# A change to a kernel

A Trainium2 kernel in raw Bass. Each change is traced through the code before it is run; then its result is given, and at the end why.

## The inputs

From the reference program:

~~~python
D_MODEL = 1024
BATCH = 1
SEQ = 1024
DEPTH = 2
DEC_BATCH = 1
DEC_SEQ = 32
PAST_LEN = 256
CHUNK = 64
Q_BLOCK = 128
N_A = (DEPTH + 1) // 2
N_B = DEPTH - N_A
PLE_DIM = 256
EPS = 1e-6
NEG = -1e30
H_A = 16
Q_RANK = 512
KV_RANK = 256
QK_NOPE = 64
QK_ROPE = 32
V_DIM = 64
ROPE_THETA = 10000.0
MLA_SCALE = (QK_NOPE + QK_ROPE) ** -0.5
H_B = 16
KV_H_B = 4
HD_B = 64
G_B = H_B // KV_H_B
FOX_SCALE = HD_B ** -0.5
FORGET_BIAS = 3.0
D_FF = ((8 * D_MODEL + 3 * 256 - 1) // (3 * 256)) * 256
kernel_name = "yoco_mla_fox_streaming_step"
_drawn_inputs = setup_inputs
def setup_inputs(seed: int = 0) -> dict:
    key = jax.random.key(seed)
    ks = iter(jax.random.split(key, 48))
    def nrm(shape, scale=1.0):
        return scale * jax.random.normal(next(ks), shape, jnp.float32)
    def gain(shape):
        return 1.0 + 0.05 * nrm(shape)
    d = D_MODEL
    return {
        "x_prompt": nrm((BATCH, SEQ, d)),
        "x_sample": nrm((DEC_BATCH, DEC_SEQ, d)),
        "p_prompt": nrm((DEPTH, BATCH, SEQ, PLE_DIM)),
        "p_sample": nrm((DEPTH, DEC_BATCH, DEC_SEQ, PLE_DIM)),
        "cache_ckv": nrm((N_A, DEC_BATCH, PAST_LEN, KV_RANK)),
        "cache_kr": nrm((N_A, DEC_BATCH, PAST_LEN, QK_ROPE)),
        "cache_k": nrm((DEC_BATCH, PAST_LEN, KV_H_B, HD_B)),
        "cache_v": nrm((DEC_BATCH, PAST_LEN, KV_H_B, HD_B)),
        "cache_logf": jax.nn.log_sigmoid(FORGET_BIAS + nrm((DEC_BATCH, PAST_LEN, H_B))),
        "w_dq": nrm((N_A, d, Q_RANK), d ** -0.5),
        "g_q": gain((N_A, Q_RANK)),
        "w_uq": nrm((N_A, Q_RANK, H_A * (QK_NOPE + QK_ROPE)), Q_RANK ** -0.5),
        "w_dkv": nrm((N_A, d, KV_RANK + QK_ROPE), d ** -0.5),
        "g_kv": gain((N_A, KV_RANK)),
        "w_uk": nrm((N_A, KV_RANK, H_A, QK_NOPE), KV_RANK ** -0.5),
        "w_uv": nrm((N_A, KV_RANK, H_A, V_DIM), KV_RANK ** -0.5),
        "w_oa": nrm((N_A, H_A * V_DIM, d), (H_A * V_DIM) ** -0.5),
        "g_shared": gain((d,)),
        "w_kb": nrm((d, KV_H_B * HD_B), d ** -0.5),
        "w_vb": nrm((d, KV_H_B * HD_B), d ** -0.5),
        "w_f": nrm((d, H_B), d ** -0.5),
        "b_f": FORGET_BIAS + 0.5 * nrm((H_B,)),
        "w_qb": nrm((N_B, d, H_B * HD_B), d ** -0.5),
        "w_ob": nrm((N_B, H_B * HD_B, d), (H_B * HD_B) ** -0.5),
        "g_mix_pre": gain((DEPTH, d)),
        "g_mix_post": gain((DEPTH, d)),
        "g_ffn_pre": gain((DEPTH, d)),
        "g_ffn_post": gain((DEPTH, d)),
        "w_gate": nrm((DEPTH, d, D_FF), d ** -0.5),
        "w_up": nrm((DEPTH, d, D_FF), d ** -0.5),
        "w_down": nrm((DEPTH, D_FF, d), D_FF ** -0.5),
        "w_ple": nrm((DEPTH, PLE_DIM, d), PLE_DIM ** -0.5),
        "g_ple_gate": gain((DEPTH, d)),
        "w_ple_gate": nrm((DEPTH, d, d), d ** -0.5),
        "g_ple_post": gain((DEPTH, d)),
    }
def setup_inputs(seed=0):
    import zlib
    import numpy as np
    out = dict(_drawn_inputs(seed))
    spreads = {}
    factors = {'g_ple_gate': 4.271}
    for name, (base, spread) in spreads.items():
        noise = np.random.default_rng([zlib.crc32(name.encode()), seed]).standard_normal(out[name].shape)
        drawn = base * np.exp(spread * noise) if base else spread * noise
        out[name] = __import__('jax').numpy.asarray(drawn.astype(out[name].dtype))
    for name, factor in factors.items():
        out[name] = (out[name] * factor).astype(out[name].dtype)
    return out
~~~

## The kernel

This version passes the check below. Parts that the changes do not touch are left out, as marked.

~~~python
from contextlib import ExitStack
import concourse.bass as bass
from concourse import mybir
F32 = mybir.dt.float32
F32R = mybir.dt.float32r
ACT = mybir.ActivationFunctionType
ALU = mybir.AluOpType
AX = mybir.AxisListType
P = 128
D = 1024
KD = D // P
SEQ, DEC, PAST = 1024, 32, 256
T = SEQ + DEC
TK = T + PAST
NB = 3
TB = T // NB
KB = 4
TKB = TK // KB
KT = (TK + P - 1) // P
H = 16
Q_RANK, KV_RANK, NOPE, ROPE, VD = 512, 256, 64, 32, 64
KVH, HD = 4, 64
# ... lines 23 to 37 left out
GAIN_AT = {name: 8 * i for i, name in enumerate(GAINS)}
# ... lines 39 to 44 left out
    first, used, gained, uses = {}, {}, {}, {}
    at, use, gain = 0, [0, 0, 0], [0, 0, 0]
    for name, n, g in LIN:
        first[name], used[name], gained[name] = at, list(use), list(gain)
# ... lines 49 to 57 left out
GROUPS = [("dq", 12), ("dkv", 6), ("kr", 3), ("uk", 8 * KB), ("uv", 2 * KT), ("uq", 48), ("oa", 24),
# ... lines 59 to 68 left out
         + [("s1", "kv", b) for b in range(NB)]
         + [(s, k, b) for s in ("s2", "s3", "s4", "s5", "s6") for k, b in CHAIN]
         + [("s7", "post", b) for b in range(NB)])
NORM_AT = {n: i for i, n in enumerate(NORMS)}
POST_GAIN = {"s2": "mix_post0", "s3": "ffn_post0", "s4": "ple_post0", "s5": "mix_post1",
             "s6": "ffn_post1", "s7": "ple_post1"}
ORDER = [7, 6, 0, 1, 5, 4, 2, 8, 3]
STEPS = len(ORDER)
# ... lines 77 to 83 stand in the diff
    _n = 3 if _i == 8 else _i + 1
    CHUNKS += [(_s, _i, _k, min(4, _n - _k)) for _k in range(0, _n, 4)]
HC = len(CHUNKS) // 2
KEYS = [(_i + 1) * P for _i in range(8)] + [DEC + PAST]
S_BANK = {7: 0, 6: 2, 0: 0, 1: 1, 5: 2, 4: 0, 2: 2, 8: 3, 3: 2}
PROB_AT = {_i: sum(KEYS[:_i]) for _i in range(9)}
OUT_PARTS = sorted([(4, 5, 6, 7), (8,), (0, 1, 2, 3)], key=lambda _t: max(ORDER.index(_i) for _i in _t))
OUT_AFTER = {max(_t, key=ORDER.index): _p for _p, _t in enumerate(OUT_PARTS)}
PART_OF = {_i: _p for _p, _t in enumerate(OUT_PARTS) for _i in _t}
def score_banks(s):
    i = ORDER[s % STEPS]
    return range(S_BANK[i], S_BANK[i] + (KEYS[i] + 511) // 512)
def banks_before(s):
    return next(t for t in range(s - 1, s - STEPS - 1, -1) if set(score_banks(t)) & set(score_banks(s)))
def part_needed(tile, hp):
    if tile != min(OUT_PARTS[PART_OF[tile]], key=ORDER.index):
        return None
    return (3 * hp + PART_OF[4] + 1 if tile == 8
            else 3 * (hp - 1) + (PART_OF[8] if tile > 3 else PART_OF[0]) + 1)
def chunk(c):
    s, i, k0, n = CHUNKS[c % (2 * HC)]
    last = k0 + n == (3 if i == 8 else i + 1)
    return s + c // (2 * HC) * PAIR, i, k0, n, last
def chunks_of(s):
    at = s // PAIR * 2 * HC
    return [at + c for c, x in enumerate(CHUNKS) if x[0] == s % PAIR]
def turn_slot(c):
    p = c % (2 * HC)
    whole = 2 * HC // TURN_SLOTS * TURN_SLOTS
    return p % TURN_SLOTS if p < whole else p - 2 * HC + TURN_SLOTS
# ... lines 114 to 131 left out
def build_program(nc, io):
    with ExitStack() as ctx:
        base = (nc.sbuf_base + 31) // 32 * 32
        end = nc.sbuf_usable_end
        def at(name, shape, dt, offset):
            n = 4
            for x in shape[1:]:
                n *= x
            n = (n + 31) // 32 * 32
            assert base + offset + n <= end, (name, base + offset + n - end)
            return nc.alloc_sbuf_tensor_at(name, shape, dt, offset=base + offset), offset + n
        res, o = at("residual", [P, KD, T], F32, 0)
        n_off = o
        nh, o = at("act_hi", [P, KD, T], F32R, o)
        nl, o = at("act_lo", [P, KD, T], F32R, o)
        cvh, _ = at("latent_hi", [P, 2, TK], F32R, n_off + 4 * T * 4)
        cvl, _ = at("latent_lo", [P, 2, TK], F32R, n_off + KD * T * 4 + 4 * T * 4)
# ... lines 149 to 157 left out
        top = o
# ... lines 159 to 170 left out
        assert o <= top
        cc, o = at("cached_latent", [P, 2, PAST], F32, scr + 4 * (2 * KD * TB + 4 * TB))
        krf, o = at("rope_key", [ROPE, T], F32, o)
        assert o <= top
        krt, _ = at("rope_table_k", [2 * ROPE, T], F32, scr - 4 * T)
# ... lines 176 to 180 left out
        assert o <= top
        hh, hl = (hh0, hh1), (hl0, hl1)
        pl, _ = at("ple_lo", [P, 2, T], F32R, scr)
        gt, _ = at("gate", [P, 2, TB], F32, norm_end)
        assert NORM_AT["s3", "pre", 2] % 2 == NORM_AT["s6", "pre", 2] % 2 == 0
        ph, o = at("ple_hi", [P, 2, T], F32R, scr + 4 * KD * TB)
        praw, o = at("ple_raw", [P, 2, T], F32, norm_end)
        assert o <= top
        yo = scr - 4 * KD * T
        fz, o = at("forget_z", [H, T], F32, yo)
        fe, o = at("forget_e", [H, T], F32, o)
        fu, o = at("forget_u", [H, T], F32, o)
        fl, o = at("forget_l", [H, T], F32, o)
        flog, o = at("forget_log", [H, TK], F32, o)
        fcum, o = at("forget_cum", [H, TK], F32, o)
        qh, o = at("q_hi", [P, 2, T], F32R, attn_off)
# ... lines 197 to 210 stand in the diff
        kraw, o = at("k_raw", [P, TK], F32, o)
        vraw, o = at("v_raw", [P, KT, VD], F32, o)
        assert o == attn_off
        ps = ctx.enter_context(nc.psum_tensor("ps", [P, 8, 512], F32))
        def sem(name):
            return ctx.enter_context(nc.semaphore(name))
        const_in = sem("const_in")
        ones_set = sem("ones_set")
        const_r = sem("const_r")
        x_in = [sem(f"x_in{b}") for b in range(NB)]
        w_raw = [sem(f"w_raw{s}") for s in range(3)]
        w_gain = [sem(f"w_gain{s}") for s in range(3)]
        w_hi = [sem(f"w_hi{s}") for s in range(3)]
        w_rdy = [sem(f"w_rdy{s}") for s in range(3)]
        lin_rd = sem("lin_rd")
        lin_ev = sem("lin_ev")
        n_sq, n_mm, n_rt = sem("norm_squares"), sem("norm_sum"), sem("norm_root")
        n_rs, n_ap, n_hi, n_done = sem("norm_rstd"), sem("norm_applied"), sem("norm_hi"), sem("norm_done")
        n_done_pool = sem("norm_done_pool")
        r_done = sem("residual_done")
        kv_raw = sem("kv_raw")
        tab_in, cache_in, p_in = sem("tab_in"), sem("cache_in"), sem("p_in")
        cc_hi, cc_lo = sem("cc_hi"), sem("cc_lo")
        kr_a, kr_done = sem("kr_products"), sem("kr_done")
        q_done = sem("q_done")
        st_out = [sem("st_out0"), sem("st_out1")]
        ckv_out, kr_out, lf_out, nck_out, y_out = (sem("ckv_out"), sem("kr_out"), sem("lf_out"),
                                                   sem("nck_out"), sem("y_out"))
        fg_rd, fu_rd, fd_rd = sem("ffn_gate_rd"), sem("ffn_up_rd"), sem("ffn_down_rd")
        f_sg, f_u, f_hi, f_lo, f_acc = (sem("ffn_silu"), sem("ffn_mul"), sem("ffn_hi_done"),
                                        sem("ffn_lo_done"), sem("ffn_acc"))
        p_hi, p_lo, g_mul = sem("ple_hi_done"), sem("ple_lo_done"), sem("gate_mul")
        fx_a, fx_v = sem("forget_act"), sem("forget_dve")
        at_raw, at_khi, at_split = sem("at_raw"), sem("at_split_hi"), sem("at_split")
        at_vraw, at_vhi, at_vsplit = sem("at_values_raw"), sem("at_values_hi"), sem("at_values_split")
        at_kr = sem("at_kr")
# ... lines 247 to 254 stand in the diff
            eng.drain().then_inc(fences[me], 1)
            for e, s in fences.items():
                if e != me:
                    eng.wait_ge(s, n)
        def rows_ready(key):
            k = NORM_AT[key]
            return (n_done_pool, POOL_COUNT[k]) if POOL_LOW[k] else (n_done, DVE_COUNT[k])
        def sum_bank(key):
# ... lines 263 to 266 left out
        def turned(c, buf):
            _, i, _, n, _ = chunk(c)
            v = ps[:, 4 + c % 2, :].rearrange("p (t q) -> p t q", q=P)
            if i < 8:
                return [(buf[:, turn_slot(c), 0:n, :], v[:, 0:n, :])]
            return [(buf[:, turn_slot(c), 0:2, 0:DEC], v[:, 0:2, 0:DEC]),
                    (buf[0:DEC, turn_slot(c), 2, 0:DEC], v[0:DEC, 2, 0:DEC])]
        def out_part(c, i, buf):
            _, tile, _, _, last = chunk(c)
            hp = c // HC
# ... lines 277 to 285 stand in the diff
        def is_out(c):
            return chunk(c)[4] and chunk(c)[1] in OUT_AFTER
        def head_parts(layer, parity):
            krows = NOPE if layer == 0 else HD + 1
# ... lines 290 to 297 stand in the diff
        @block.sync
        def _(sp):
            def load_unit(name, slot, use, unit):
                if not (isinstance(use, int) and use == 0):
                    sp.wait_ge(w_rdy[slot], use)
                sp.dma_start(wraw[:, slot, :], io["units"][unit]).then_inc(w_raw[slot], 16)
            def lin_load(name, j):
                slot, use, _ = USES[name, j]
# ... lines 306 to 320 left out
            for name in ("dkv", "kr"):
                for j in range(dict((n, c) for n, c, _ in LIN)[name]):
# ... lines 323 to 333 left out
            def store(slot, dst, src, waits, count=1):
                for s, v in waits:
                    sp.wait_ge(s, v)
                sp.dma_start(dst, src).then_inc(st_out[slot], 16)
# ... lines 338 to 343 left out
            for g in range(2 * KT):
                half, kt = g // KT, g % KT
                rows = min(P, TK - kt * P)
# ... lines 347 to 354 left out
            def attn_loads(layer, h, kv, after=None):
# ... lines 356 to 360 left out
                else:
                    sp.dma_start(kraw[0:HD, 0:T], io["kT_h"][kv]).then_inc(at_raw, 16)
                    sp.dma_start(kraw[0:HD, T:TK], io["ckT"][kv]).then_inc(at_raw, 16)
# ... lines 364 to 367 left out
                if layer == 0:
                    sp.dma_start(vraw[:, 0:KT - 1, :], io["vA_full"][h]).then_inc(at_vraw, 16)
                    sp.dma_start(vraw[0:TK % P, KT - 1, :], io["vA_last"][h]).then_inc(at_vraw, 16)
                else:
                    sp.dma_start(vraw[:, 0:8, :], io["v_full"][kv]).then_inc(at_vraw, 16)
                    sp.dma_start(vraw[0:DEC, 8, :], io["v_new"][kv]).then_inc(at_vraw, 16)
                    sp.dma_start(vraw[DEC:P, 8, :], io["cv0"][kv]).then_inc(at_vraw, 16)
                    sp.dma_start(vraw[:, 9, :], io["cv1"][kv]).then_inc(at_vraw, 16)
                    sp.dma_start(vraw[0:DEC, 10, :], io["cv2"][kv]).then_inc(at_vraw, 16)
# ... lines 377 to 383 left out
            sp.wait_ge(st_out[0], 16 * (4 + KT + 1))
            sp.wait_ge(st_out[1], 16 * (4 + KT))
            sp.wait_ge(kr_out, 16)
            for r in range(2):
                rows = slice(NOPE + r * ROPE, NOPE + (r + 1) * ROPE)
                sp.dma_start(kraw[rows, 0:T], io["kr_out"]).then_inc(at_kr, 16)
                sp.dma_start(kraw[rows, T:TK], io["ckrT"]).then_inc(at_kr, 16)
# ... lines 391 to 394 left out
            for s in range(2):
                sp.wait_ge(st_out[s], 16 * (4 + KT + 8))
# ... lines 397 to 434 left out
            sp.dma_start(flog[:, T:TK], io["clfT"]).then_inc(cache_in, 16)
# ... lines 436 to 438 left out
            for tt in range(9):
                rows = min(P, T - tt * P)
# ... lines 441 to 456 left out
            sp.wait_ge(st_out[0], 16 * (4 + KT + 8 + 1 + 5 + 1))
            sp.wait_ge(st_out[1], 16 * (4 + KT + 8 + 1 + 4))
# ... lines 459 to 463 left out
            for s in range(2):
                sp.wait_ge(st_out[s], 16 * (4 + KT + 8 + 1 + (5 - s) + 4))
# ... lines 466 to 482 left out
        def _(pool):
            LAST = {}
            def split(slot, use, gain, gained=None, free=None):
                raw = wraw[:, slot, :]
                pool.wait_ge(w_raw[slot], use * 16 + 16)
                if gain is not None:
                    g = gains[:, GAIN_AT[gain]:GAIN_AT[gain] + 8].unsqueeze(2).to_broadcast((P, 8, P))
                    raw8 = raw.rearrange("p (k m) -> p k m", k=8)
                    pool.tensor_tensor(raw8, raw8, g, ALU.mult).then_inc(w_gain[slot], 1)
# ... lines 492 to 494 left out
                pool.tensor_tensor(wh[:, slot, :], raw, ones[:, 0:1].to_broadcast((P, UW)), ALU.mult).then_inc(w_hi[slot], 1)
                pool.wait_ge(w_hi[slot], use + 1)
                pool.tensor_tensor(wl[:, slot, :], raw, wh[:, slot, :].bitcast(F32), ALU.subtract).then_inc(w_rdy[slot], 1)
# ... lines 498 to 516 left out
            def low(s, b):
# ... lines 518 to 520 left out
                pool.tensor_tensor(nl[:, :, c], y[:, :, c], nh[:, :, c].bitcast(F32), ALU.subtract).then_inc(n_done_pool, 1)
            def attn_split(layer, parity, h, first):
                rows, values = head_parts(layer, parity)
                for parts, raw_in, landed, used, per_head, half, done in (
# ... lines 525 to 530 left out
                    for hi, lo, raw, m, w in parts:
                        one = (ones[0:m, 0:1].to_broadcast((m, w)) if w else
                               ones[:, 0:1].unsqueeze(2).to_broadcast((P, KT - 1, VD)))
                        last = pool.tensor_tensor(hi, raw, one, ALU.mult)
                    last.then_inc(half, 1)
                    pool.wait_ge(half, h - layer)
                    for hi, lo, raw, m, w in parts:
                        last = pool.tensor_tensor(lo, raw, hi.bitcast(F32), ALU.subtract)
                    last.then_inc(done, 1)
# ... lines 540 to 597 left out
        def _(pe):
            def three(out, ah, al, bh, bl, first, last):
                nc.tensor.matmul(out, ah, bh, start=first, stop=False)
                nc.tensor.matmul(out, ah, bl, start=False, stop=False)
                return nc.tensor.matmul(out, al, bh, start=False, stop=last)
# ... lines 603 to 607 left out
            def lin_unit(g0, b0, slot, use, xh, xl, K, heads, M, blocks, first_waits=()):
                pe.wait_ge(w_rdy[slot], use + 1)
                n = 0
                for m in range(heads):
                    for b, (c, w) in enumerate(blocks):
# ... lines 613 to 617 left out
                        for k in range(K):
                            ah, al = wcols(slot, (m * K + k) * P, M)
                            mm = three(out, ah, al, xh[:, k, c:c + w], xl[:, k, c:c + w], k == 0, k == K - 1)
                        n += 1
                        mm.then_inc(lin_rd, 1)
            TBL = [(b * TB, TB) for b in range(NB)]
            def lin_static(name, xh, xl, K=8, heads=1, M=P, blocks=TBL, waits=()):
# ... lines 625 to 639 left out
            def norm(key, K):
# ... lines 641 to 643 left out
                for j in range(K):
                    if j % (K // 2) == 0:
                        pe.wait_ge(n_sq, 2 * k + 1 + j // (K // 2))
                    mm = nc.tensor.matmul(ps[:, sum_bank(key), 0:TB], ones[:], sq[:, k % 2, j, :], start=(j == 0),
                                          stop=(j == K - 1))
                mm.then_inc(n_mm, 1)
            def blockwise(name, xh, xl, s, waits=()):
# ... lines 651 to 658 left out
                slot, use, _ = USES[name, 4]
                lin_unit(g, g, slot, use, xh, xl, 8, 1, P, TBL)
                for b in range(NB):
                    for u in range(5, 8):
                        g = GROUP0[name] + 5 * NB + b * NB + (u - 5)
                        slot, use, _ = USES[name, u]
# ... lines 665 to 672 left out
            lin_static("dq", nh, nl, waits=n_ready("s0"))
# ... lines 674 to 681 left out
            for half in range(2):
                pe.wait_ge(w_rdy[half], USED["uv"][half] + 1)
                for kt in range(KT):
                    g = GROUP0["uv"] + half * KT + kt
                    rows = min(P, TK - kt * P)
                    bank_free(g)
                    for k in range(2):
                        c = slice(kt * P, kt * P + rows)
                        bh, bl = wcols(half, k * 512, 512)
                        mm = three(ps[0:rows, bank(g), :], cvh[:, k, c], cvl[:, k, c], bh, bl, k == 0, k == 1)
                    mm.then_inc(lin_rd, 1)
            lin_loop("uq", nh, nl, K=4, heads=2)
            fence(pe, "pe", 2)
            def attn_pe(layer):
                rows = P if layer == 0 else HD + 1
                base_n = layer * H * STEPS
                def scores(pair_no, s, first):
                    hp, i = s // STEPS, ORDER[s % STEPS]
# ... lines 700 to 702 left out
                    elif s % STEPS == 0:
                        pe.wait_ge(at_split, pair_no * 2 + (layer * (H - 1) + hp))
                    if not (first and banks_before(s) < 0):
                        pe.wait_ge(at_e, pair_no * PAIR + (base_n + banks_before(s) + 1))
                    qc = slice(i * P, i * P + (P if i < 8 else DEC))
                    M = P if i < 8 else DEC
                    k0, k1 = (0, (i + 1) * P) if i < 8 else (SEQ, TK)
                    buf = S_BANK[i]
# ... lines 711 to 713 left out
                    while c < k1:
                        w = min(512, k1 - c)
                        out = ps[0:M, buf + nb, 0:w]
                        dg = masked and (c + w == k1 if i < 8 else c == k0)
                        mm = three(out, qh[0:rows, hp, qc], ql[0:rows, hp, qc], kh[0:rows, hp, c:c + w],
                                   kl[0:rows, hp, c:c + w], True, not dg)
                        if dg:
                            dc = w - P if i < 8 else 0
                            mm = nc.tensor.matmul(ps[0:M, buf + nb, dc:dc + M], ident_r[0:M, 0:M],
                                                  mask_r[0:M, layer, 0:M], start=False, stop=True)
                        c += w
                        nb += 1
                    mm.then_inc(at_s, 1)
                base_c = layer * H * HC
# ... lines 728 to 734 stand in the diff
                    s, tile, k0, n, _ = chunk(c)
                    M = P if tile < 8 else DEC
                    if tile < 8:
                        turn_waits(i, c, first)
                    for j in range(n):
                        kt = k0 + j
                        kr = P if (tile < 8 or kt < 2) else DEC
                        mm = nc.tensor.transpose(ps[0:kr, 4 + c % 2, j * P:j * P + M],
                                                 pr[0:M, PROB_AT[tile] + kt * P:PROB_AT[tile] + kt * P + kr],
                                                 ident[0:M, 0:M])
                    mm.then_inc(at_t, 1)
                def pv(i, c, first):
                    _, tile, k0, n, last = chunk(c)
                    hp = c // HC
# ... lines 749 to 769 stand in the diff
                        if not drain:
                            scores(i, s, first)
                        for c in chunks_of(s - T_LAG):
                            if c < 0 and first:
                                continue
                            sample = chunk(c)[1] == 8
                            if sample:
                                turn_waits(i, c, first)
                                pv(i, c - PV_LAG, first)
                            turn(i, c, first)
                            if (c >= PV_LAG or not first) and not sample:
                                pv(i, c - PV_LAG, first)
                    if drain:
                        for c in range(-PV_LAG, 0):
                            pv(i, c, False)
                pair(0, True)
                with pe.Fori(1, H // 2) as i:
                    pair(i, False)
                pair(H // 2, False, True)
            attn_pe(0)
            fence(pe, "pe", 3)
            def ffn_pe(layer):
# ... lines 792 to 794 left out
                def down(f, par, d, blocks_first=False):
# ... lines 796 to 801 left out
                    mm = three(ps[:, 6 + d % 2, 0:TB], wh[:, 2, m * P:(m + 1) * P], wl[:, 2, m * P:(m + 1) * P],
                               hh[par][:, b * TB:(b + 1) * TB], hl[par][:, b * TB:(b + 1) * TB], True, True)
                    mm.then_inc(fd_rd, 1)
                def products(f, slot, b, first=False, among=lambda n: None):
# ... lines 806 to 808 left out
                    for k in range(KD):
                        xh, xl = nh[:, k, b * TB:(b + 1) * TB], nl[:, k, b * TB:(b + 1) * TB]
                        ah, al = wcols(slot, k * P, P)
                        for pas, (a, x) in enumerate(((ah, xh), (ah, xl), (al, xh))):
                            mm = nc.tensor.matmul(ps[:, 3 * slot + b, 0:TB], a, x, start=(k == 0 and pas == 0),
                                                  stop=(k == KD - 1 and pas == 2))
                            if k == KD - 1 and pas == 2:
                                mm.then_inc(rd, 1)
# ... lines 817 to 848 left out
            def tail_pe(layer):
# ... lines 850 to 858 left out
                blockwise(f"pg{layer}", nh, nl, f"s{s0 + 2}", waits=n_ready(f"s{s0 + 1}"))
# ... lines 860 to 867 left out
            for tt in range(9):
                g = GROUP0["vb"] + tt
                rows = min(P, T - tt * P)
                bank_free(g)
                for k in range(KD):
                    bh, bl = wcols(k // 4, (k % 4) * KVH * HD, KVH * HD)
                    c = slice(tt * P, tt * P + rows)
                    mm = three(ps[0:rows, bank(g), 0:KVH * HD], nh[:, k, c], nl[:, k, c], bh, bl, k == 0, k == KD - 1)
                mm.then_inc(lin_rd, 1)
# ... lines 877 to 883 left out
        def _(act):
            def take(g, b, out, rows, w, func=ACT.Copy, **kw):
                act.wait_ge(lin_rd, g + 1)
                nc.scalar.activation(out, ps[0:rows, b, 0:w], func, **kw).then_inc(lin_ev, 1)
            SRC = {"q": (0, 4), "kv": (4, 2)}
            def squares(key, waits):
# ... lines 890 to 895 left out
                src = res if kind == "pre" else y
                for (j0, j1), half_waits in zip(halves(K), waits):
                    for sm, v in half_waits:
                        act.wait_ge(sm, v)
                    nc.scalar.activation(sq[:, k % 2, j0:j1, :], src[:, k0 + j0:k0 + j1, c], ACT.Square).then_inc(n_sq, 1)
# ... lines 901 to 908 left out
            def high(key):
                k = NORM_AT[key]
                _, kind, b = key
                if kind != "post":
                    c = slice(b * TB, (b + 1) * TB)
                    out, src, K = {"kv": (cvh, y[:, 6:8], 2), "q": (nh, y, 4), "pre": (nh, y, KD)}[kind]
                    for h, (j0, j1) in enumerate(halves(K)):
                        act.wait_ge(n_ap, 2 * k + 1 + h)
                        nc.scalar.activation(out[:, j0:j1, c], src[:, j0:j1, c], ACT.Copy).then_inc(n_hi, 1)
            def link(before, key, behind, waits):
# ... lines 919 to 928 left out
            def norms(keys, waits):
                squares(keys[0], waits(keys[0]))
                for before, key, behind in zip([None] + keys, keys, keys[1:] + [None]):
                    link(before, key, behind, waits)
                high(keys[-1])
            def norms_among(keys, last_groups, waits):
# ... lines 935 to 940 left out
                for before, key, behind in zip(keys, keys[1:], keys[2:] + [None]):
                    link(before, key, behind, waits)
# ... lines 943 to 964 left out
            nc.scalar.activation(cvh[:, :, T:TK], cc[:], ACT.Copy).then_inc(cc_hi, 1)
# ... lines 966 to 972 left out
            for g in range(2 * KT):
                rows = min(P, TK - (g % KT) * P)
                act.wait_ge(st_out[g % 2], 16 * (4 + g // 2))
                take(GROUP0["uv"] + g, bank(GROUP0["uv"] + g), stg[0:rows, g % 2, 0:512], rows, 512)
            with act.Fori(0, 4) as i:
                for h in range(4):
                    act.wait_ge(st_out[h % 2], i * 32 + 16 * (4 + KT + h // 2))
# ... lines 980 to 983 left out
            def attn_act(layer):
                base_n, base_c = layer * H * STEPS, layer * H * HC
                def exps(i, s, first):
                    tile = ORDER[s % STEPS]
                    M = P if tile < 8 else DEC
                    k = s % STEPS
                    act.wait_ge(at_nm, i * PAIR + (base_n + s + 1))
# ... lines 991 to 997 stand in the diff
                        act.wait_ge(at_pv, i * (2 * HC) + (base_c + slot_before(c) + 1))
                    for dst, src in turned(c, pth):
                        last = nc.scalar.activation(dst, src, ACT.Copy)
# ... lines 1001 to 1008 stand in the diff
                        todo = [] if drain else [s]
# ... lines 1010 to 1021 stand in the diff
                    pair(i, False)
                pair(H // 2, False, True)
            def first_head_hi(layer):
                act.wait_ge(at_raw, 32 if layer == 0 else 32 * H + 64)
                act.wait_ge(at_vraw, 32 if layer == 0 else 32 * H + 80)
                for hi, _, raw, _, _ in sum(head_parts(layer, 0), []):
                    last = nc.scalar.activation(hi, raw, ACT.Copy)
                last.then_inc(first_hi, 1)
            act.wait_ge(at_kr, 64)
            for b in range(2):
                last = nc.scalar.activation(kh[NOPE:P, b, :], kraw[NOPE:P, :], ACT.Copy)
            last.then_inc(fix_hi, 1)
# ... lines 1034 to 1036 left out
            def ffn_act(layer):
                f0 = layer * NF
                def tile(f, par, first):
                    for b in range(NB):
# ... lines 1041 to 1043 left out
                        nc.scalar.activation(sg[:, b, :], ps[:, b, 0:TB], ACT.Silu).then_inc(f_sg, 1)
# ... lines 1045 to 1095 left out
            for m in range(2):
                act.wait_ge(st_out[m], 16 * (4 + KT + 8))
# ... lines 1098 to 1100 left out
            for b in range(NB):
                g = GROUP0["wf"] + b
                take(g, bank(g), fz[:, b * TB:(b + 1) * TB], H, TB, ACT.Identity,
                     bias=gains[0:H, GAIN_AT["bf"]:GAIN_AT["bf"] + 1])
# ... lines 1105 to 1110 left out
            for tt in range(9):
                rows = min(P, T - tt * P)
                act.wait_ge(st_out[tt % 2], 16 * (4 + KT + 8 + 1 + tt // 2))
                g = GROUP0["vb"] + tt
                take(g, bank(g), stg[0:rows, tt % 2, 0:KVH * HD], rows, KVH * HD)
            with act.Fori(0, 4) as i:
                for m in range(2):
                    act.wait_ge(st_out[m], i * 16 + 16 * (4 + KT + 8 + 1 + 5 - m))
# ... lines 1119 to 1127 left out
        def _(dve):
            V = nc.vector
            def apply(key):
# ... lines 1131 to 1133 left out
                src = {"pre": res[:, :, c], "post": y[:, :, c], "q": y[:, 0:4, c], "kv": y[:, 4:6, c]}[kind]
                raw = y[:, :, c] if kind == "pre" else src
                K = {"q": 4, "kv": 2}.get(kind, KD)
                dve.wait_ge(n_rt, k + 1)
                V.reciprocal(rs[:, k % 2, :], rt[:, k % 2, :]).then_inc(n_rs, 1)
                dve.wait_ge(n_rs, k + 1)
                if kind == "kv":
                    V.tensor_tensor(raw, src, rs[:, k % 2, :].unsqueeze(1).to_broadcast((P, K, TB)),
                                    ALU.mult).then_inc(kv_raw, 1)
                    dve.wait_ge(kv_raw, b + 1)
                    for j in range(K):
                        at_g = GAIN_AT["kv"] + j
                        V.tensor_scalar(y[:, 6 + j, c], y[:, 4 + j, c], gains[:, at_g:at_g + 1], None,
                                        ALU.mult).then_inc(n_ap, 1)
                    return
                by = rs[:, k % 2, :].unsqueeze(1).to_broadcast((P, K // 2, TB))
                for j0, j1 in halves(K):
                    V.tensor_tensor(raw[:, j0:j1, :], src[:, j0:j1, :], by, ALU.mult).then_inc(n_ap, 1)
                if kind == "post":
                    for h, (j0, j1) in enumerate(halves(K)):
                        dve.wait_ge(n_ap, 2 * k + 1 + h)
                        for j in range(j0, j1):
                            at_g = GAIN_AT[POST_GAIN[s]] + j
                            last = V.scalar_tensor_tensor(res[:, j, c], y[:, j, c], gains[:, at_g:at_g + 1],
                                                          res[:, j, c], ALU.mult, ALU.add)
                        last.then_inc(r_done, 1)
            def low(key):
                k = NORM_AT[key]
                _, kind, b = key
# ... lines 1163 to 1166 left out
                for h, (j0, j1) in enumerate(halves(K)):
                    dve.wait_ge(n_hi, 2 * HI_COUNT[k] - 1 + h)
                    last = V.tensor_tensor(lo[:, j0:j1, c], raw[:, j0:j1, c], hi[:, j0:j1, c].bitcast(F32), ALU.subtract)
                last.then_inc(n_done, 1)
# ... lines 1171 to 1177 left out
            V.memset(ones[:], 1.0).then_inc(ones_set, 1)
            norms([("s0", "pre", b) for b in range(NB)])
            dve.wait_ge(const_in, 48)
            V.tensor_copy(ident_r[:], ident[:])
            V.tensor_copy(mask_r[:], wraw[:, 2, 0:2 * P].rearrange("p (a q) -> p a q", a=2)).then_inc(const_r, 1)
            dve.wait_ge(tab_in, 16)
            for b in range(NB):
                c = slice(b * TB, (b + 1) * TB)
                dve.wait_ge(lin_ev, GROUP0["kr"] + b + 1)
                V.tensor_tensor(y[0:ROPE, 6, c], y[0:ROPE, 6, c], krt[0:ROPE, c], ALU.mult)
                V.tensor_tensor(krf[:, c], y[ROPE:2 * ROPE, 6, c], krt[ROPE:2 * ROPE, c], ALU.mult).then_inc(kr_a, 1)
                dve.wait_ge(kr_a, b + 1)
                V.tensor_tensor(krf[:, c], krf[:, c], y[0:ROPE, 6, c], ALU.add).then_inc(kr_done, 1)
# ... lines 1191 to 1193 left out
            V.tensor_tensor(cvl[:, :, T:TK], cc[:], cvh[:, :, T:TK].bitcast(F32), ALU.subtract).then_inc(cc_lo, 1)
            fence(dve, "dve", 1)
            dve.wait_ge(tab_in, 32)
            with dve.Fori(0, 4) as i:
                for h in range(4):
                    for b in range(NB):
                        c = slice(b * TB, (b + 1) * TB)
                        dve.wait_ge(lin_ev, i * 12 + (GROUP0["uq"] + h * NB + b + 1))
                        V.tensor_tensor(stg[:, h % 2, c], stg[:, h % 2, c], cs[:, c], ALU.mult).then_inc(q_done, 1)
            fence(dve, "dve", 2)
            def attention(layer):
                base_n, base_c = layer * H * STEPS, layer * H * HC
                def neg_max(i, s):
                    k, tile = s % STEPS, ORDER[s % STEPS]
# ... lines 1208 to 1246 stand in the diff
                pair(H // 2, False, True)
            def ffn(layer):
                f0 = layer * NF
                events = sorted([(p, "down", d) for d, p in enumerate(D_AT)]
                                + [(72 + 24 * (b + 1), "mul", b) for b in range(NB)]
                                + [(108 + 21 * b, "lo", b) for b in range(NB)])
                def down(f, d, first, blocks_first=False):
                    m, b = (d % KD, d // KD) if blocks_first else (d // NB, d % NB)
                    c = slice(b * TB, (b + 1) * TB)
                    dve.wait_ge(fd_rd, f * 24 + (24 * f0 + d + 1))
                    if first:
                        V.tensor_copy(y[:, m, c], ps[:, 6 + d % 2, 0:TB]).then_inc(f_acc, 1)
                    else:
                        V.tensor_tensor(y[:, m, c], ps[:, 6 + d % 2, 0:TB], y[:, m, c], ALU.add).then_inc(f_acc, 1)
                def tile(f, par, first, second=False):
                    for _, what, x in events:
                        c = slice(x * TB, (x + 1) * TB)
# ... lines 1264 to 1266 left out
                        elif what == "mul":
                            dve.wait_ge(f_sg, f * 3 + (3 * f0 + x + 1))
                            dve.wait_ge(fu_rd, f * 3 + (3 * f0 + x + 1))
                            V.tensor_tensor(sg[:, x, :], ps[:, 3 + x, 0:TB], sg[:, x, :], ALU.mult).then_inc(f_u, 1)
                        else:
                            dve.wait_ge(f_hi, f * 3 + (3 * f0 + x + 1))
                            V.tensor_tensor(hl[par][:, c], sg[:, x, :], hh[par][:, c].bitcast(F32),
                                            ALU.subtract).then_inc(f_lo, 1)
# ... lines 1275 to 1281 left out
            def tail(layer):
# ... lines 1283 to 1288 left out
                V.tensor_tensor(pl[:], praw[:], ph[:].bitcast(F32), ALU.subtract).then_inc(p_lo, 1)
                def gated(i, n):
                    m, b = group_place(n)
                    c = slice(b * TB, (b + 1) * TB)
                    dve.wait_ge(lin_ev, i * 6 + (GROUP0[f"pg{layer}"] + n + 1))
                    V.tensor_tensor(y[:, i * 2 + m, c], gt[:, n % 2, :], y[:, i * 2 + m, c], ALU.mult).then_inc(g_mul, 1)
                with dve.Fori(0, 2) as i:
                    for n in range(2 * NB):
                        gated(i, n)
                for n in range(4 * NB, 24):
                    gated(0, n)
                    if n == 6 * NB + 2:
                        norms([(f"s{s0 + 2}", "post", 0)])
            def first_head_lo(layer):
                dve.wait_ge(first_hi, layer + 1)
                for hi, lo, raw, _, _ in sum(head_parts(layer, 0), []):
# ... lines 1305 to 1310 stand in the diff
            first_head_lo(0)
            attention(0)
            fence(dve, "dve", 3)
            tail(0)
            norms([("s4", k, b) for k, b in CHAIN[1:]])
            fence(dve, "dve", 4)
            link = [0]
# ... lines 1318 to 1322 left out
            chained(V.tensor_scalar(fu[:], fe[:], 1.0, None, ALU.add))
            dve.wait_ge(fx_a, 3)
            chained(V.scalar_tensor_tensor(fe[:], fu[:], -1.0, fe[:], ALU.add, ALU.subtract))
            chained(V.reciprocal(fu[:], fu[:]))
            chained(V.tensor_tensor(fe[:], fe[:], fu[:], ALU.mult))
            chained(V.tensor_tensor(fl[:], fl[:], fe[:], ALU.subtract))
            chained(V.scalar_tensor_tensor(flog[:, 0:T], fz[:], 0.0, fl[:], ALU.min, ALU.subtract))
            dve.wait_ge(cache_in, 32)
            def scan(cols, initial):
                n = cols.stop - cols.start
                chained(V.tensor_tensor_scan(fcum[:, cols], ones[0:H, 0:1].to_broadcast((H, n)), flog[:, cols],
                                             initial, ALU.mult, ALU.add))
            scan(slice(T, TK), 0.0)
            scan(slice(0, SEQ), 0.0)
# ... lines 1337 to 1342 stand in the diff
            last.then_inc(fix_lo, 1)
            first_head_lo(1)
            attention(1)
            fence(dve, "dve", 6)
            tail(1)
            norms([("s7", "post", b) for b in range(1, NB)])
def _weight_units(np, w):
    def cols(m, width=P):
        r, c = m.shape
        return m.reshape(r // P, P, c // width, width).transpose(2, 1, 0, 3).reshape(c // width, P, -1)
    def packed(tiles, n):
        t, p, c = tiles.shape
        return tiles.reshape(t // n, n, p, c).transpose(0, 2, 1, 3).reshape(t // n, p, n * c)
    def padded(m):
        out = np.zeros((m.shape[0], P), m.dtype)
        out[:, :m.shape[1]] = m
        return cols(out)
# ... lines 1360 to 1363 left out
    kr = w["w_dkv"][0][:, KV_RANK:]
    def ffn(i):
        g, u = cols(w["w_gate"][i]), cols(w["w_up"][i])
# ... lines 1367 to 1386 left out
    for name, n, _ in LIN:
        assert parts[name].shape == (n, P, UW), (name, parts[name].shape)
    return np.concatenate([parts[name] for name, _, _ in LIN])
def _gain_table(np, w):
# ... lines 1391 to 1401 left out
    cols = {"mix_pre0": eight(w["g_mix_pre"][0], every), "q": eight(w["g_q"][0], [0, 1, 2, 3] * 2),
# ... lines 1403 to 1426 left out
def kernel(**w):
# ... lines 1428 to 1448 left out
    def dram(name, shape, kind="Internal"):
# ... lines 1450 to 1476 left out
    def rows(a):
# ... lines 1478 to 1487 left out
~~~

## The check

Each version is built for the chip and then run in the instruction-level simulator with its race detector on. The run must end, and the outputs must be finite and agree with the reference within bounds. A version can fail by a data race, a semaphore race, a deadlock, NaN or inf, wrong values, a read of memory that it has not written, or a refusal by the build. The simulator fills memory that was never written with NaN and refuses most reads of bytes that still belong to an earlier tile.

## Change 1, to the kernel above

~~~diff
--- before.py
+++ after.py
@@ -77,7 +77,7 @@
 PAIR = 2 * STEPS
 T_LAG = 4
 TURN_SLOTS = 4
-PV_LAG, OUT_LAG = 2, 2
+PV_LAG, OUT_LAG, HI_LAG, LO_LAG = 2, 2, 3, 4
 CHUNKS = []
 for _s in range(PAIR):
     _i = ORDER[_s % STEPS]
@@ -197,14 +197,15 @@
         ql, o = at("q_lo", [P, 2, T], F32R, o)
         kh, o = at("k_hi", [P, 2, TK], F32R, o)
         kl, o = at("k_lo", [P, 2, TK], F32R, o)
-        vh, o = at("v_hi", [P, 2, KT, VD], F32R, o)
+        vh, o = at("v_hi", [P, 2, KT, 2 * VD], F32R, o)
         vl, o = at("v_lo", [P, 2, KT, VD], F32R, o)
         pr, o = at("probs", [P, sum(KEYS)], F32, o)
         pth, o = at("probs_t_hi", [P, TURN_SLOTS, 4, P], F32R, o)
         ptl, o = at("probs_t_lo", [P, TURN_SLOTS, 4, P], F32R, o)
         nmx, o = at("neg_max", [P, STEPS], F32, o)
-        rsum, o = at("row_sum", [P, STEPS], F32, o)
-        rinv, o = at("row_inv", [P, STEPS], F32, o)
+        rinv, o = at("sum_inv", [VD, 512], F32, o)
+        ou, o = at("head_out", [P, 512 + DEC], F32, o)
+        assert o <= top
         assert o <= top
         rawoff = attn_off - 3 * UW * 4
         qraw, o = at("q_raw", [P, T], F32, rawoff)
@@ -247,8 +248,7 @@
         fix_hi, fix_lo, first_hi, first_split = (sem("fixed_rows_hi"), sem("fixed_rows_lo"), sem("first_head_hi"),
                                                  sem("first_head_split"))
         at_s, at_t, at_pv = sem("at_scores"), sem("at_turned"), sem("at_pv")
-        at_nm, at_r, at_p, at_lo, at_olo = (sem("at_negmax"), sem("at_rinv"), sem("at_probs"),
-                                            sem("at_pt_lo"), sem("at_o_lo"))
+        at_nm, at_r, at_o, at_lo = (sem("at_negmax"), sem("at_sum_inv"), sem("at_head_out"), sem("at_pt_lo"))
         at_e, at_hi, at_ohi = sem("at_exp"), sem("at_pt_hi"), sem("at_o_hi")
         fences = {e: sem(f"fence_{e}") for e in ("pe", "act", "dve", "pool", "sp")}
         def fence(eng, me, n):
@@ -277,9 +277,10 @@
             rows = slice(64 * (hp % 2), 64 * (hp % 2) + 64)
             pair = i + (-1 if c < 0 else 0)
             part = OUT_AFTER[tile]
-            cols, src = ((slice(SEQ, T), ps[0:VD, 7, 0:DEC]) if tile == 8 else
-                         (slice(512, SEQ), ps[0:VD, 7, :]) if tile > 3 else (slice(0, 512), ps[0:VD, 6, :]))
-            return buf[rows, pair, cols], src, 3 * hp + part + 1
+            n = 3 * hp + part + 1
+            cols, b, w = ((slice(SEQ, T), 7, DEC) if tile == 8 else
+                          (slice(512, SEQ), 7, 512) if tile > 3 else (slice(0, 512), 6, 512))
+            return buf[rows, pair, cols], ou[rows, 512:512 + DEC] if tile == 8 else ou[rows, 0:512], ps[0:VD, b, 0:w], ps[VD:2 * VD, b, 0:w], n
         def score_tile(tile):
             M = P if tile < 8 else DEC
             return ps[0:M, 0:4, :].rearrange("p a b -> p (a b)")[:, 512 * S_BANK[tile]:512 * S_BANK[tile] + KEYS[tile]]
@@ -290,8 +291,8 @@
             qrows = P if layer == 0 else HD
             rows = [(qh[0:qrows, parity, :], ql[0:qrows, parity, :], qraw[0:qrows, :], qrows, T),
                     (kh[0:krows, parity, :], kl[0:krows, parity, :], kraw[0:krows, :], krows, TK)]
-            values = [(vh[:, parity, 0:KT - 1, :], vl[:, parity, 0:KT - 1, :], vraw[:, 0:KT - 1, :], P, 0),
-                      (vh[0:TK % P, parity, KT - 1, :], vl[0:TK % P, parity, KT - 1, :],
+            values = [(vh[:, parity, 0:KT - 1, 0:VD], vl[:, parity, 0:KT - 1, :], vraw[:, 0:KT - 1, :], P, 0),
+                      (vh[0:TK % P, parity, KT - 1, 0:VD], vl[0:TK % P, parity, KT - 1, :],
                        vraw[0:TK % P, KT - 1, :], TK % P, VD)]
             return rows, values
         block = ctx.enter_context(nc.Block())
@@ -728,7 +729,7 @@
                 def turn_waits(i, c, first):
                     s, _, k0, _, _ = chunk(c)
                     if k0 == 0:
-                        pe.wait_ge(at_p, i * PAIR + (base_n + s + 1))
+                        pe.wait_ge(at_e, i * PAIR + (base_n + s + 1))
                     if not (first and c < 2):
                         pe.wait_ge(at_lo, i * (2 * HC) + (base_c + c - 1))
                 def turn(i, c, first):
@@ -749,21 +750,21 @@
                     if k0 == 0:
                         need = part_needed(tile, hp)
                         if need is not None and not (first and need <= 0):
-                            pe.wait_ge(at_olo, i * 6 + (3 * layer * H + need))
+                            pe.wait_ge(at_o, i * 6 + (3 * layer * H + need))
                     if c % HC == 0 and not (first and c == 0):
                         pe.wait_ge(at_vsplit, i * 2 + (layer * (H - 1) + hp))
                     pe.wait_ge(at_lo, i * (2 * HC) + (base_c + c + 1))
                     M = P if tile < 8 else DEC
-                    if tile < 8:
-                        out = ps[0:VD, 6 + tile // 4, (tile % 4) * P:(tile % 4 + 1) * P]
-                    else:
-                        out = ps[0:VD, 7, 0:DEC]
+                    b, c0 = (6 + tile // 4, (tile % 4) * P) if tile < 8 else (7, 0)
                     for j in range(n):
                         kt = k0 + j
                         kr = P if (tile < 8 or kt < 2) else DEC
                         vt = kt if tile < 8 else 8 + kt
-                        mm = three(out, vh[0:kr, hp % 2, vt, :], vl[0:kr, hp % 2, vt, :], pth[0:kr, turn_slot(c), j, 0:M],
-                                   ptl[0:kr, turn_slot(c), j, 0:M], kt == 0, last and j == n - 1)
+                        ah, al = vh[0:kr, hp % 2, vt, :], vl[0:kr, hp % 2, vt, :]
+                        bh, bl = pth[0:kr, turn_slot(c), j, 0:M], ptl[0:kr, turn_slot(c), j, 0:M]
+                        nc.tensor.matmul(ps[:, b, c0:c0 + M], ah, bh, start=(kt == 0), stop=False)
+                        nc.tensor.matmul(ps[0:VD, b, c0:c0 + M], al, bh, start=False, stop=False)
+                        mm = nc.tensor.matmul(ps[:, b, c0:c0 + M], ah, bl, start=False, stop=(last and j == n - 1))
                     mm.then_inc(at_pv, 1)
                 def pair(i, first, drain=False):
                     for s in range(T_LAG if drain else PAIR):
@@ -991,7 +992,7 @@
                     if not (first and s < STEPS):
                         act.wait_ge(at_t, i * (2 * HC) + (base_c + chunks_of(s - STEPS)[-1] + 1))
                     nc.scalar.activation(pr[0:M, PROB_AT[tile]:PROB_AT[tile] + KEYS[tile]], score_tile(tile), ACT.Exp,
-                                         bias=nmx[0:M, k:k + 1], accum_out=rsum[0:M, k:k + 1]).then_inc(at_e, 1)
+                                         bias=nmx[0:M, k:k + 1]).then_inc(at_e, 1)
                 def hi(i, c, first):
                     act.wait_ge(at_t, i * (2 * HC) + (base_c + c + 1))
                     if not (first and slot_before(c) < 0):
@@ -1001,8 +1002,8 @@
                     last.then_inc(at_hi, 1)
                 def outs(i, c):
                     if is_out(c):
-                        dst, src, _ = out_part(c, i, nh)
-                        act.wait_ge(at_pv, i * (2 * HC) + (base_c + c + 1))
+                        dst, src, _, _, n = out_part(c, i, nh)
+                        act.wait_ge(at_o, i * 6 + (3 * layer * H + n))
                         nc.scalar.activation(dst, src, ACT.Copy).then_inc(at_ohi, 1)
                 def pair(i, first, drain=False):
                     for s in range(T_LAG if drain else PAIR):
@@ -1010,12 +1011,12 @@
                         for c in chunks_of(s - T_LAG):
                             if c >= 0 or not first:
                                 hi(i, c, first)
-                            if c >= OUT_LAG or not first:
-                                outs(i, c - OUT_LAG)
+                            if c >= HI_LAG or not first:
+                                outs(i, c - HI_LAG)
                             while todo:
                                 exps(i, todo.pop(), first)
                     if drain:
-                        for c in range(-OUT_LAG, 0):
+                        for c in range(-HI_LAG, 0):
                             outs(i, c)
                 pair(0, True)
                 with act.Fori(1, H // 2) as i:
@@ -1208,39 +1209,40 @@
                     M = P if tile < 8 else DEC
                     dve.wait_ge(at_s, i * PAIR + (base_n + s + 1))
                     V.tensor_reduce(nmx[0:M, k:k + 1], score_tile(tile), AX.X, ALU.max, negate=True).then_inc(at_nm, 1)
-                def normalise(i, s):
-                    k, tile = s % STEPS, ORDER[s % STEPS]
-                    M = P if tile < 8 else DEC
-                    p = pr[0:M, PROB_AT[tile]:PROB_AT[tile] + KEYS[tile]]
-                    dve.wait_ge(at_e, i * PAIR + (base_n + s + 1))
-                    V.reciprocal(rinv[0:M, k:k + 1], rsum[0:M, k:k + 1]).then_inc(at_r, 1)
-                    dve.wait_ge(at_r, i * PAIR + (base_n + s + 1))
-                    V.tensor_scalar(p, p, rinv[0:M, k:k + 1], None, ALU.mult).then_inc(at_p, 1)
                 def lo(i, c):
                     dve.wait_ge(at_hi, i * (2 * HC) + (base_c + c + 1))
                     for (dst, src), (hi, _) in zip(turned(c, ptl), turned(c, pth)):
                         last = V.tensor_tensor(dst, src, hi.bitcast(F32), ALU.subtract)
                     last.then_inc(at_lo, 1)
-                def outs(i, c):
+                def scaled(i, c):
                     if is_out(c):
-                        dst, src, n = out_part(c, i, nl)
+                        _, out, num, den, n = out_part(c, i, nl)
+                        w = out.shape[-1]
+                        dve.wait_ge(at_pv, i * (2 * HC) + (base_c + c + 1))
+                        V.reciprocal(rinv[:, 0:w], den).then_inc(at_r, 1)
+                        dve.wait_ge(at_r, i * 6 + (3 * layer * H + n))
+                        V.tensor_tensor(out, num, rinv[:, 0:w], ALU.mult).then_inc(at_o, 1)
+                def out_lo(i, c):
+                    if is_out(c):
+                        dst, src, _, _, n = out_part(c, i, nl)
                         dve.wait_ge(at_ohi, i * 6 + (3 * layer * H + n))
-                        V.tensor_tensor(dst, src, out_part(c, i, nh)[0].bitcast(F32), ALU.subtract).then_inc(at_olo, 1)
+                        V.tensor_tensor(dst, src, out_part(c, i, nh)[0].bitcast(F32), ALU.subtract)
                 def pair(i, first, drain=False):
                     for s in range(T_LAG if drain else PAIR):
                         if not drain:
                             neg_max(i, s)
-                        todo = [s - 1] if (s >= 1 or not first) and not (drain and s > 0) else []
-                        while todo:
-                            normalise(i, todo.pop())
                         for c in chunks_of(s - T_LAG):
                             if c >= 0 or not first:
                                 lo(i, c)
                             if c >= OUT_LAG or not first:
-                                outs(i, c - OUT_LAG)
+                                scaled(i, c - OUT_LAG)
+                            if c >= LO_LAG or not first:
+                                out_lo(i, c - LO_LAG)
                     if drain:
-                        for c in range(-OUT_LAG, 0):
-                            outs(i, c)
+                        for c in range(-LO_LAG, 0):
+                            if c >= -OUT_LAG:
+                                scaled(i, c)
+                            out_lo(i, c)
                 pair(0, True)
                 with dve.Fori(1, H // 2) as i:
                     pair(i, False)
@@ -1305,6 +1307,7 @@
                     last = V.tensor_tensor(lo, raw, hi.bitcast(F32), ALU.subtract)
                 last.then_inc(first_split, 1)
             dve.wait_ge(fix_hi, 1)
+            V.memset(vh[:, :, :, VD:2 * VD].bitcast(F32), 1.0)
             for b in range(2):
                 last = V.tensor_tensor(kl[NOPE:P, b, :], kraw[NOPE:P, :], kh[NOPE:P, b, :].bitcast(F32), ALU.subtract)
             last.then_inc(fix_lo, 1)
@@ -1337,6 +1340,7 @@
             scan(slice(SEQ, T), fcum[:, TK - 1:TK])
             chained(V.tensor_scalar(fcum[:], fcum[:], -1.0, None, ALU.mult))
             fence(dve, "dve", 5)
+            V.memset(vh[:, :, :, VD:2 * VD].bitcast(F32), 1.0)
             for b in range(2):
                 V.memset(qh[HD:HD + 1, b, :].bitcast(F32), 1.0)
                 last = V.memset(ql[HD:HD + 1, b, :].bitcast(F32), 0.0)
~~~

### Trace

1. Hunks in order.
- Lags: `HI_LAG, LO_LAG = 3, 4` added.
- SBUF: `vh` widens to `2 * VD`; `rsum` goes; `rinv` becomes [64, 512]; new `ou` [128, 544].
- Semaphores: `at_p`, `at_olo` go, `at_o` comes.
- `out_part`: returns an `ou` slice, numerator `ps[0:64, b]`, denominator `ps[64:128, b]`, count n.
- `head_parts`: values written to `vh[..., 0:VD]`.
- `turn_waits`: waits `at_e` instead of `at_p`.
- `pv`: waits `at_o`; matmuls write 128, 64, 128 partitions of banks 6/7.
- `exps`: accumulator output dropped.
- ACT `outs`: copies `ou` to `nh` after `at_o`, lag 3.
- DVE: `normalise` removed; `scaled` (lag 2) and `out_lo` (lag 4, no increment) added.
- Two DVE memsets of 1.0 into `vh[..., VD:2*VD]`, viewed as F32.

2. Space. Growth per partition: `vh` +2·11·64·4 = 5632; `rsum` −64; `rinv` 2048 − 64 = +1984; `ou` +2176; total 9728 bytes against `assert o <= top`. The lines fixing `top` and `attn_off` are left out, so the margin cannot be formed.

3. Chunks of one head (ORDER 7,6,0,1,5,4,2,8,3; counts 2,2,1,1,2,2,1,1,1): tile 7 c0–1, tile 6 c2–3, tile 0 c4, tile 1 c5, tile 5 c6–7, tile 4 c8–9, tile 2 c10, tile 8 c11, tile 3 c12; HC = 13. Output chunks: c9 (part 0, n = 3hp+1), c11 (n = 3hp+2), c12 (n = 3hp+3). In the second head they are c22, c24, c25, with n = 4, 5, 6, matching `i * 6`.

4. Removed `normalise`. It carried the waits on `at_e`, `at_r` and the `at_p` increment. Is `pr` still ordered? PE transposes wait `at_e ≥ base_n+s+1`, raised by the Exp that writes `pr`; the next Exp on that slot waits `at_t` of `chunks_of(s - STEPS)[-1]`. With DVE off `pr`, those two waits cover both directions.

5. `pv` accumulation. The first matmul has `start=(kt == 0)` over all 128 partitions. The Trainium skill, "PSUM — Partial Sum Buffer", says such a start clears the bits of the whole bank in the written quadrants, not the data, and warns against two open groups per bank. Each tile's chunks are consecutive, so tile 6's start (c2) comes after tile 7's stop (c1). The middle matmul adds `vl`·`pth` to partitions 0–63 only; partitions 64–127 collect ones·(hi+lo), the row sum. Sample chunk kt=2 uses `vh[0:32, ., 10, :]`, covered by the memset over all partitions and all KT.

6. PSUM reuse. `scaled(9)` waits `at_pv ≥ 10`, reads bank 7. `pv(11)` (tile 8) needs 3hp+1, raised by that multiply. `pv(13)` (tile 7, hp 1) needs 3·0+1+1 = 2, `scaled(11)`. `pv(17)` (tile 0) needs 3, `scaled(12)`. `pv(10)` writes bank 6 only. The reciprocal before each multiply is finished through `at_r`. Both banks are guarded.

7. Cycles? DVE order: lo(11), scaled(9), lo(12), lo(13), scaled(11), out_lo(9), lo(14), scaled(12), lo(15), out_lo(11), lo(16), out_lo(12). ACT: hi(12), outs(9), hi(13), hi(14), outs(11), hi(15), outs(12). PE issues pv(9) before turn(11) (sample case), pv(11) after turn(13). scaled(11) needs pv(11), which needs `at_lo ≥ 12` and `at_o ≥ 1`, both earlier on DVE. hi(14) needs turn(14), behind pv(11), and a slot wait on an earlier pv. out_lo(9) needs outs(9), needing only scaled(9). Drain: c = −13..−1 in the loop give scaled up to −3 and out_lo up to −5; the tail gives out_lo(−4), then scaled(−2), out_lo(−2), scaled(−1), out_lo(−1); ACT gives outs(−4) in the loop, then −2, −1. The counts close without a cycle.

8. Operands of `scaled`. The reciprocal reads PSUM partitions 64–127 and writes SBUF 0–63. The multiply has one PSUM input and one SBUF input, both from partition 0, so only one tensor input is from PSUM and no two SBUF inputs differ in quadrant. `out_lo` reads `ou[rows]` and `nh[rows]`, same start partition 0 or 64.

9. `rinv` reuse. scaled(9) multiply reads `rinv[:, 0:512]`; scaled(11) reciprocal overwrites `rinv[:, 0:32]` after `at_pv ≥ 12`; pv(11) waited `at_o ≥ 1`, so that is chained. scaled(12) reciprocal waits `at_pv ≥ 13`; does pv(12) know scaled(11)'s multiply finished? pv(12) waits `at_lo ≥ 13`, lo(12), issued before scaled(11). No semaphore chain exists; only lo(14), with its `at_hi` wait, sits between on DVE. This is a same-engine write after read, resting on the VectorE queue alone.

10. `ou` reuse, head 0, rows 0:64. scaled(9) writes `ou[0:64, 0:512]`; ACT outs(9) and DVE out_lo(9) read it; scaled(12) (tile 3) rewrites the same columns. ACT's read: out_lo(9) waits `at_ohi ≥ 1` before scaled(12), which closes it. DVE's read in out_lo(9) has no increment at all; scaled(12)'s multiply waits `at_r` for a later DVE reciprocal. The PSUM page gives VectorE's queue as strict FIFO and engine-attached increments as firing on completion, so this leans on in-order completion. Read after write: out_lo(9) reads `ou` via `at_o` → outs → `at_ohi`, fully chained. Rows 0:64 return at head 2, long after `at_ohi` for n = 3 was waited.

11. `nl` after the dropped `at_olo`. The last out_lo precedes `fence(dve, "dve", 3)`, whose `drain().then_inc` PE waits for before reading `nl`. The drain closes that.

12. Memsets. Layer 0: `V.memset(vh...)` carries no increment; the next DVE instructions raise `fix_lo` and `first_split`. The PE wait on those is in left-out lines; later `at_lo` waits in `pv` come from DVE instructions issued after it, the same in-order reliance as step 10. Layer 1 repeats it after fence 5, since the region is reused between layers. Pool writes only columns 0:64 of each 128, disjoint bytes. The write is F32 through a bitcast and the matmul reads F32R; 1.0 is exact in both, and whether the build checks that pairing the Trainium skill does not say.

13. Values. Exp with bias −max gives a row sum of at least about 1, so the reciprocal is finite. Numerator over denominator per query column equals the former normalised product; columns of bank 7 map to tiles 4–7 as `cols` 512:1024.

14. Weighing. No fault certain on every schedule was found. Possible first: a build refusal on 9728 extra bytes, undecidable from the printed lines. Next: a race report on the same-engine overwrites of `rinv` and `ou` (steps 9, 10). The riskiest new access is scaled(12) rewriting `ou[rows, 0:512]`; ACT's read is closed by `dve.wait_ge(at_ohi, ...)` in out_lo(9), DVE's by queue order and `dve.wait_ge(at_r, ...)`. A pass is the likelier outcome, with a data race the main alternative.

Verdict before the run: it passes the check (chance of passing: 60 in 100).

### Result

The version failed with a data race.

~~~text
RaceCondition: Single-core race (core 0)
WRITE(sum_inv_97) without proper synchronization with prior op READ(sum_inv_97) which is DVE instruction #150, but this WRITE is only synchronized with DVE instructions through #149.
Prior Instruction I-13329 : DVE TensorTensor wait:S[at_sum_inv]>=2 out=[dt.float32@head_out_98_set+512:[[544, 64], [1, 32]]] in=[dt.float32@ps_set+3584:[[4096, 64], [1, 32]], dt.float32@sum_inv_97_set:[[512, 64], [1, 32]]] op=AluOpType.mult  update:S[at_head_out]++1
Current Instruction I-13335 : DVE Reciprocal wait:S[at_pv]>=13 out=[dt.float32@sum_inv_97_set:[[512, 64], [1, 512]]] in=[dt.float32@ps_set+265216:[[4096, 64], [1, 512]]]  update:S[at_sum_inv]++1
~~~

## Trying a fix

Step 9 found it: DVE #150, the `at_sum_inv` >= 2 multiply of scaled(11), reads `rinv`, and scaled(12)'s reciprocal, waiting `at_pv` >= 13, is synchronized only through #149. DVE must wait on `at_o` for each multiply before leaving `scaled`.

~~~diff
--- before.py
+++ after.py
@@ -1223,4 +1223,5 @@
                         dve.wait_ge(at_r, i * 6 + (3 * layer * H + n))
                         V.tensor_tensor(out, num, rinv[:, 0:w], ALU.mult).then_inc(at_o, 1)
+                        dve.wait_ge(at_o, i * 6 + (3 * layer * H + n))
                 def out_lo(i, c):
                     if is_out(c):
~~~

Every later reciprocal now follows the completed multiply, also across pairs and layers. The count is the one ACT already waits for, and the multiply precedes the wait on DVE, so no cycle appears. For `ou`, scaled(12)'s multiply waits on its own reciprocal, queued after out_lo(9), which should cover that read. `nmx` stays ordered through `at_e` and `at_s`. The remaining risk is layer 1, whose second memset of `vh` the failed run had not reached, and the final values. Chance of passing: 85 in 100.

The patched version passed the check.

The run confirms that the completion wait removes the race, and that `ou` needed no wait of its own under this check. It does not show how the patched version behaves on a chip, where it was not run. The patch cures the fault. Placed right after the multiply, the wait also holds the `out_lo` and `lo` that follow, though only the next reciprocal needs it. No part of the change is taken back.

## Why change 1 failed

The rule comes from the message: the checker wants a VectorE write synchronized with an earlier VectorE read even on the same engine, and queue order did not count. Before the change each step had its own column `rinv[0:M, k:k + 1]`, and its reuse was chained through `at_p`, `at_t` and `at_e`.

Chip harm is unsettled: the Trainium skill, "VectorE: DVE Perf Modes", gives a measured same-engine read-after-write hazard, cleared by one intervening instruction; this case is a write after a read, and two instructions intervene.

The trace in hindsight. Step 9 found the exact pair and wrote "No semaphore chain exists", yet step 14 said "No fault certain on every schedule was found" and forecast a pass. It listed the race report only as the alternative. A missing chain is a property of the code: the reciprocal's single wait on `at_pv` and `part_needed` returning None for tile 3 hold on every schedule, so that finding should have ranked first. Strict FIFO, as cited in step 10, orders the queue; it does not say that an earlier read has finished before a later write begins.

Step 14 also named `ou` as the riskiest access, though the `rinv` overwrite comes one instruction earlier in `scaled`. The patched version passed with the `ou` overwrite left as it was: its multiply waits `at_r` from a reciprocal queued after `out_lo`. That is a counted completion behind the read, which the `rinv` overwrite lacked.

Two slips: step 9's "only lo(14)" omits out_lo(9), which also lies between. Step 7's drain covers c = −5..−1, not "−13..−1"; its conclusions survive.

To carry over. When a per-step scratch slot becomes one shared buffer that VectorE both reads and rewrites, check for each consecutive use that the rewriting instruction's waits chain back to the increment of the previous reader, or of a later compute instruction on the same engine. If one pair has no chain and no drain of VectorE between, expect the race detector to report it, queue order notwithstanding.
